# A change to a kernel

A Trainium2 kernel in Tile for eight cores. Each change is traced through the code before it is run; then its result is given, and at the end why.

## The inputs

From the reference program:

~~~python
D_MODEL = 1024
BATCH = 1
SEQ = 1024
DEPTH = 1
RET_HEADS = 4
RET_DK = 128
RET_DV = 256
RET_CHUNK = 128
GLA_HEADS = 4
GLA_DK = 128
GLA_DV = 256
GLA_RANK = 16
GLA_TAU = 16.0
GLA_LOG_GATE_MIN = -1.0
GLA_CHUNK = 64
SWA_Q_HEADS = 16
SWA_KV_HEADS = 4
SWA_HEAD_DIM = 64
SWA_WINDOW = 128
N_BRANCH = 3
BRANCH_WIDTH = RET_HEADS * RET_DV
D_FF = -(-8 * D_MODEL // (3 * 256)) * 256
NORM_EPS = 1e-6
GN_EPS = 1e-5
IN_SPLITS = (
    RET_HEADS * RET_DK, RET_HEADS * RET_DK, RET_HEADS * RET_DV, RET_HEADS * RET_DV,
    GLA_HEADS * GLA_DK, GLA_HEADS * GLA_DK, GLA_HEADS * GLA_DV, GLA_HEADS * GLA_DV, GLA_RANK,
    SWA_Q_HEADS * SWA_HEAD_DIM, SWA_KV_HEADS * SWA_HEAD_DIM, SWA_KV_HEADS * SWA_HEAD_DIM,
    N_BRANCH * D_MODEL,
)
D_IN = sum(IN_SPLITS)
kernel_name = "hybrid_retnet_gla_swa_gated_block"
_drawn_inputs = setup_float32
def setup_float32(seed: int = 0) -> dict:
    key = jax.random.key(0)
    ks = jax.random.split(key, 17)
    f32 = jnp.float32
    def nrm(k, shape, scale):
        return jax.random.normal(k, shape, f32) * scale
    def gain(k, n):
        return 1.0 + nrm(k, (DEPTH, n), 0.05)
    return {
        'x': nrm(ks[0], (BATCH, SEQ, D_MODEL), 1.0),
        'norm_mix_pre': gain(ks[1], D_MODEL),
        'norm_mix_post': gain(ks[2], D_MODEL),
        'w_in': nrm(ks[3], (DEPTH, D_MODEL, D_IN), D_MODEL ** -0.5),
        'ret_norm_w': gain(ks[4], RET_HEADS * RET_DV),
        'ret_norm_b': nrm(ks[5], (DEPTH, RET_HEADS * RET_DV), 0.02),
        'gla_w_alpha2': nrm(ks[6], (DEPTH, GLA_RANK, GLA_HEADS * GLA_DK), GLA_RANK ** -0.5),
        'gla_b_alpha': nrm(ks[7], (DEPTH, GLA_HEADS * GLA_DK), 0.1),
        'gla_norm_w': gain(ks[8], GLA_HEADS * GLA_DV),
        'attn_sinks': nrm(ks[9], (DEPTH, SWA_Q_HEADS), 0.5),
        'w_branch': nrm(ks[10], (DEPTH, N_BRANCH, BRANCH_WIDTH, D_MODEL), BRANCH_WIDTH ** -0.5),
        'w_out': nrm(ks[11], (DEPTH, D_MODEL, D_MODEL), D_MODEL ** -0.5),
        'norm_ffn_pre': gain(ks[12], D_MODEL),
        'norm_ffn_post': gain(ks[13], D_MODEL),
        'ffn_w_gate': nrm(ks[14], (DEPTH, D_MODEL, D_FF), D_MODEL ** -0.5),
        'ffn_w_up': nrm(ks[15], (DEPTH, D_MODEL, D_FF), D_MODEL ** -0.5),
        'ffn_w_down': nrm(ks[16], (DEPTH, D_FF, D_MODEL), D_FF ** -0.5),
    }
def setup_float32(seed=0):
    import zlib
    import numpy as np
    out = dict(_drawn_inputs(seed))
    spreads = {}
    factors = {'ret_norm_b': 4.897, 'attn_sinks': 3.247}
    for name, (base, spread) in spreads.items():
        noise = np.random.default_rng([zlib.crc32(name.encode()), seed]).standard_normal(out[name].shape)
        drawn = base * np.exp(spread * noise) if base else spread * noise
        out[name] = __import__('jax').numpy.asarray(drawn.astype(out[name].dtype))
    for name, factor in factors.items():
        out[name] = (out[name] * factor).astype(out[name].dtype)
    return out
def setup_inputs():
    return {k: jnp.asarray(v).astype(jnp.bfloat16) for k, v in setup_float32(0).items()}
~~~

## The kernel

This version passes the check below. Parts that the changes do not touch are left out, as marked.

~~~python
import math
import concourse.bass as bass
from concourse import mybir
from concourse.replica_groups import get_cc_xor_peer_info
F32 = mybir.dt.float32
BF16 = mybir.dt.bfloat16
I32 = mybir.dt.int32
U8 = mybir.dt.int8
ACT = mybir.ActivationFunctionType
ALU = mybir.AluOpType
AX = mybir.AxisListType
S = 1024
D = 1024
NT = 8
KD = 8
DFF = 2816
NF = DFF // 128
NEG = -1.0e30
GROUP = [list(range(8))]
C_GQ, C_GA, C_SQ, C_SK, C_GATE = 3072, 6144, 6160, 7184, 7696
KB = 1024
Z1 = 87 * KB
Z2 = 127 * KB
ZT = 177 * KB
TOP = 208 * KB - 160
OFF = {}
def _lay(start, items):
    for name, kb in items:
        OFF[name] = int(start)
        start += kb * KB
    return int(start)
_e = _lay(0, [("wbr0", 16), ("wbr2", 16), ("wbr1", 16), ("wout", 16), ("rcvg", 6), ("rcvs", 2),
              ("rcvl", 4), ("fin0", 0.5), ("fin1", 0.5), ("fin2", 0.5), ("fin3", 0.5), ("xo0", 1), ("xo1", 1), ("wpost_e", 1), ("wpre2_e", 1), ("wpre2T", 0.03125), ("wpostT", 0.03125),
              ("scratch", 0.03125), ("wpost2_b", 2), ("ident", 0.25), ("ones", 0.25), ("mhalf", 0.03125),
              ("eps4", 0.03125), ("eps1", 0.03125), ("rq", 0.5), ("rb", 0.25)])
assert _e <= Z1
_lay(OFF["wout"], [("xn0", 1), ("xn1", 1)] + [(f"ho{i}", 0.5) for i in range(4)])
_lay(OFF["wbr1"], [("za", 4), ("zm", 4), ("bcum", 4), ("junka", 2), ("junkv", 2)])
_e = _lay(Z1, [(f"hT{i}", 4) for i in range(4)] + [("wqk", 4), ("wvg", 8), ("wsq", 2), ("wskv", 3.25), ("wgt", 6), ("setup", 0.5)])
assert _e <= Z2
_e = _lay(Z2, [("vt", 4), ("ga_t", 4), ("gb_t", 4), ("sdec", 4), ("edec", 4), ("einv", 4),
               ("L", 8), ("P", 8), ("smask", 2), ("bias", 2), ("AT", 2), ("cmask", 0.5),
               ("sqz", 4), ("sv", 1), ("ob", 2), ("gaT", 2), ("qdT", 2), ("kiT", 2), ("skT", 2),
               ("msgg", 6), ("msgs", 2), ("lnw", 1.5), ("w_tmp", 1), ("dist", 1), ("dist_i", 1),
               ("ones_u", 0.5), ("w_eff", 1), ("b_eff", 0.5), ("th", 1), ("gs", 1)])
SMALL0, SMALL1 = _e, TOP
assert _e < TOP, _e
_lay(OFF["edec"], [("msgl", 4)])
_lay(OFF["AT"], [("wpre", 0.25)])
_lay(OFF["wout"], [("PT", 4)])
_lay(OFF["smask"], [("kit", 2)])
_lay(OFF["gaT"], [("y", 2)])
_lay(OFF["lnw"], [("st", 2)])
_e = _lay(Z1, [(f"w{a}{i}", 8 if i < 5 else 4) for i in range(6) for a in "gu"])
assert _e <= ZT
_lay(OFF["wg0"], [(f"every{i}", 3.5) for i in range(4)])
_lay(0, [(f"wd{i}", 8) for i in range(6)])
_e = _lay(ZT, [("mT", 2), ("ms", 4), ("mm2", 4), ("yw", 4), ("xoT", 2), ("x1T", 2), ("x1f", 2), ("h2T", 2),
               ("hid", 5.5), ("sg", 2), ("n3", 0.0625)])
assert _e <= TOP, _e
_lay(OFF["yw"], [("ywT", 2), ("x1wT", 2)])
def input_shard_spec():
    head = ("core_b", "hbm")
# ... lines 64 to 72 left out
def kernel(tc, ins, outs):
    nc = tc.nc
    out = outs[0]
    pid_sp = nc.sync.partition_id()
    pid_dve = nc.vector.partition_id()
    x = ins["x"][0]
    w_in = ins["w_in"][0].rearrange("(k p) c -> p k c", p=128)
# ... lines 80 to 82 left out
    ):
        small = [SMALL0]
        seen = {}
        def kt(shape, dt, name, bufs=1):
            free = math.prod(shape[1:]) * mybir.dt.size(dt)
            off = OFF.get(name, seen.get(name))
            if off is None:
                off = seen[name] = small[0]
                small[0] += -(-free // 32) * 32 * bufs
                assert small[0] <= SMALL1, (name, small[0])
            return keep.tile(shape, dt, name=name, tag=name, bufs=bufs, offset=off)
        def bank(shape, dt=F32, name="mm", tag="mm", bufs=8):
            return psp.tile(shape, dt, name=name, tag=tag, bufs=bufs)
        wbr = [None, None, None]
        ident = kt([128, 128], BF16, "ident")
        mhalf = kt([128, 8], F32, "mhalf")
        ones = kt([128, 128], BF16, "ones")
        eps4 = kt([128, 1], F32, "eps4")
        eps1 = kt([128, 1], F32, "eps1")
# ... lines 102 to 105 left out
        rcvl = kt([128, 8, 2, 128], BF16, "rcvl")
        xo = [kt([128, 512], BF16, f"xo{h}") for h in range(2)]
        wpostT = kt([128, KD], BF16, "wpostT")
        wpre2T = kt([128, KD], BF16, "wpre2T")
        wpost2_b = kt([128, D], BF16, "wpost2_b")
        hT = [kt([128, NT, 2, 128], BF16, f"hT{i}") for i in range(4)]
        def h_tile(k, t):
            return hT[k // 2][:, t, k % 2, :]
        def h_half(k, half):
            return hT[k // 2][:, half * 4 : half * 4 + 4, k % 2, :]
        ET = mybir.EngineType
        with (
            tc.manual_schedule(engines={ET.PE, ET.Activation, ET.DVE, ET.Pool, ET.SP}),
            tc.collective(
                replica_groups=GROUP,
                shared_outs=[rcvg[:], rcvs[:], rcvl[:]] + [piece[:] for piece in hT], sems=7,
            ) as cc,
        ):
            for h in range(2):
                nc.sync.dma_start(out=xo[h][:], in_=x[:, h * 512 : (h + 1) * 512])
            wpre = kt([KD, 128], BF16, "wpre")
            nc.sync.dma_start(
                out=wpre[:], in_=ins["norm_mix_pre"][0].rearrange("(k p) -> k p", p=128)
            )
            wskv = kt([128, KD, 208], BF16, "wskv")
            kv_off = (pid_sp // 2) * 64
            nc.sync.dma_start(out=wskv[:, :, 192:208], in_=w_in[:, :, C_GA : C_GA + 16])
            nc.sync.dma_start(
                out=wskv[:, :, 128:192], in_=w_in[:, :, bass.ds(C_SK + 256 + kv_off, 64)]
            )
            nc.sync.dma_start(out=wskv[:, :, 0:64], in_=w_in[:, :, bass.ds(C_SK + kv_off, 64)])
            alpha2 = kt([16, 128], BF16, "alpha2")
            nc.sync.dma_start(out=alpha2[:], in_=ins["gla_w_alpha2"][0])
            balpha = kt([128, 1], BF16, "balpha")
            nc.sync.dma_start(out=balpha[:], in_=ins["gla_b_alpha"].rearrange("o p -> p o"))
            sink = kt([128, 2], BF16, "sink")
            nc.sync.dma_start(out=sink[:], in_=ins["attn_sinks"][0:1, :].to_broadcast([128, 2]))
            wsq = kt([128, KD, 128], BF16, "wsq")
            nc.sync.dma_start(out=wsq[:], in_=w_in[:, :, bass.ds(C_SQ + pid_sp * 128, 128)])
            def after(ins, sent):
                tc.add_manual_dep(
                    ins.ins, sent.name,
                    mybir.DependencyInfo(
                        mybir.DependencyClass.Sync, mybir.DependencyReason.DATA
                    ),
                    reason="bulk loads behind the messages",
                )
            ones_f = kt([128, 128], BF16, "setup")
            nc.gpsimd.memset(ones_f[:], 1.0)
            nc.gpsimd.memset(mhalf[:], -0.5)
            nc.gpsimd.affine_select(
                out=ident[:], in_=ones_f[:], pattern=[[-1, 128]],
                compare_op=ALU.is_equal, fill=0.0, base=0, channel_multiplier=1,
            )
            scratch = kt([128, 1], F32, "scratch")
            tc.keep_in_program_order(nc.scalar.activation(scratch[:], ident[:, 0:1], ACT.Sqrt))
            smask = kt([128, NT, 128], BF16, "smask")
            nc.vector.memset(smask[:], 1.0)
            nc.vector.memset(smask[:, :, 0:1], 0.0)
            sv = kt([128, NT, 64], BF16, "sv")
            tab = kt([128, 7, 8], F32, "tab")
            nc.gpsimd.memset(tab[:], 0.0)
            nc.gpsimd.memset(tab[:, 0, 0:4], 1.0)
            nc.gpsimd.memset(tab[:, 1, 4:8], 1.0)
            nc.gpsimd.memset(tab[:, 3, 0:4], 1e-5)
            nc.gpsimd.memset(tab[:, 6, 0:4], 1e30)
            nc.gpsimd.memset(tab[:, 3, 4:8], 1e-6)
            rx = kt([128, 8], F32, "ssx")
            jk = kt([128, 512], BF16, "junka")
            nc.scalar.activation(jk[:], xo[0][:], ACT.Square, accum_out=rx[:, 0:1])
            jk = kt([128, 512], BF16, "junkv")
            nc.vector.scalar_tensor_tensor(
                out=jk[:], in0=xo[1][:], scalar=1.0, in1=xo[1][:], op0=ALU.mult, op1=ALU.mult,
                accum_out=rx[:, 1:2],
            )
            nc.gpsimd.tensor_scalar(rx[:, 2:3], rx[:, 0:1], 1.0 / D, 1e-6, ALU.mult, ALU.add)
# ... lines 182 to 228 left out
            for i, nm in enumerate(("ret_norm_w", "ret_norm_b", "gla_norm_w")):
                nc.sync.dma_start(out=lnw[:, i, :], in_=ins[nm][0:1, :].to_broadcast([128, 256]))
            base_sp = (pid_sp // 4) * 3072 + (pid_sp % 4) * 128
            wqk = kt([128, KD, 2, 128], BF16, "wqk")
            for a in (1, 0):
                nc.sync.dma_start(
                    out=wqk[:, :, a, :], in_=w_in[:, :, bass.ds(base_sp + 512 * a, 128)]
                )
            wgt = kt([128, KD, 3, 128], BF16, "wgt")
            nc.sync.dma_start(
                out=wgt[:].rearrange("p k n c -> p k (n c)"),
                in_=w_in[:, :, bass.ds(C_GATE + pid_sp * 384, 384)],
            )
            def proj(lhs_of_k, half, m=128):
                ps = bank([m, 512])
                for k in range(KD):
                    nc.tensor.matmul(
                        ps[:].rearrange("p (a c) -> p a c", a=4), lhsT=lhs_of_k(k),
                        rhs=h_half(k, half), start=(k == 0), stop=(k == KD - 1),
                    )
                return slice(half * 512, (half + 1) * 512), ps
            for _ in range(14):
                nc.tensor.matmul(warm[:], lhsT=ident[:], rhs=smask[:, 0:4, :], start=True, stop=True)
            nc.gpsimd.tensor_copy(wskv[:, :, 64:128], wskv[:, :, 0:64])
            vps = [bank([128, 4, 80]) for _ in range(2)]
            qps = [bank([128, 4, 128]) for _ in range(2)]
            kps = [bank([128, 4, 128]) for _ in range(2)]
            gat = kt([128, NT, 16], BF16, "gat")
            gaT = kt([16, S], BF16, "gaT")
            for i in range(4):
                ks = (2 * i, 2 * i + 1)
                for half in range(2):
                    for j in range(4):
                        for k in ks:
                            nc.tensor.matmul(
                                vps[half][:, j, :], lhsT=h_tile(k, half * 4 + j),
                                rhs=wskv[:, k, 128:208], start=(k == 0 and j == 0),
                                stop=(k == KD - 1 and j == 3),
                            )
                    if i == 3:
                        ts = slice(half * 4, half * 4 + 4)
                        nc.vector.tensor_copy(gat[:, ts, :], vps[half][:, :, 64:80])
                        nc.scalar.copy(sv[:, ts, :], vps[half][:, :, 0:64])
                for pss, w in ((kps, wskv), (qps, wsq)):
                    for half in range(2):
                        for k in ks:
                            nc.tensor.matmul(
                                pss[half][:], lhsT=w[:, k, 0:128], rhs=h_half(k, half),
                                start=(k == 0), stop=(k == KD - 1),
                            )
                    if i == 3 and w is wskv:
                        pst = bank([16, S], BF16)
                        for t in range(NT):
                            nc.tensor.transpose(
                                pst[:, t * 128 : (t + 1) * 128], gat[:, t, :], ident[:]
                            )
                        nc.vector.tensor_copy(gaT[:], pst[:])
            nc.gpsimd.memset(ones[:], 1.0 / D)
            nc.gpsimd.memset(eps4[:], 4e-6)
            nc.gpsimd.memset(eps1[:], 1e-6)
            sqz = kt([128, 2, S], BF16, "sqz")
            nc.gpsimd.memset(sqz[:], 0.0)
            for h in range(4):
                nc.gpsimd.memset(tab[:, 2, h : h + 1], 16.0 * math.log1p(-(2.0 ** (-5 - h))))
            for q in range(16):
                nc.gpsimd.memset(
                    tab[:, 4 + q % 2, q // 2 : q // 2 + 1], -(2.0 ** (-8.0 * (q + 1) / 16))
                )
            cst = kt([128, 7], F32, "cst")
            nc.vector.tensor_copy(
                cst[:], tab[:, :, bass.ds(pid_dve, 1)].rearrange("p a o -> p (a o)")
            )
            sel_ret, sel_gla, zcap, eps_h = (cst[:, i : i + 1] for i in range(4))
            zoff = kt([128, 1], F32, "zoff")
            nc.gpsimd.tensor_copy(zoff[:], balpha[:])
            nc.gpsimd.tensor_add(zoff[:], zoff[:], cst[:, 6:7])
            nsel_ret = kt([128, 1], F32, "nsel_ret")
            nc.gpsimd.tensor_scalar_mul(nsel_ret[:], sel_ret, -1.0)
# ... lines 307 to 319 left out
            nc.gpsimd.affine_select(
                out=bias[:], in_=bias[:], pattern=[[0, 2], [1, 256]],
                compare_op=ALU.is_ge, fill=NEG, base=-1, channel_multiplier=-1,
            )
            sink_f = kt([128, 2], F32, "sink_f")
            nc.gpsimd.tensor_copy(sink_f[:], sink[:])
            w_eff = kt([128, 256], BF16, "w_eff")
            b_eff = kt([128, 256], BF16, "b_eff")
            w_tmp = kt([128, 256], F32, "w_tmp")
            nc.gpsimd.tensor_scalar_mul(w_tmp[:], lnw[:, 0, :], hsel[:, 0:1])
            nc.gpsimd.tensor_scalar_mul(b_eff[:], lnw[:, 1, :], hsel[:, 0:1])
            cmask = kt([128, 4, 128], U8, "cmask")
            ones_u = kt([128, 4, 128], U8, "ones_u")
            nc.gpsimd.memset(ones_u[:], 1)
            nc.gpsimd.affine_select(
                out=cmask[:], in_=ones_u[:], pattern=[[0, 4], [1, 128]],
                compare_op=ALU.is_ge, fill=0.0, base=0, channel_multiplier=-1,
            )
            AT = kt([128, NT, 128], BF16, "AT")
            nc.gpsimd.memset(AT[:], 0.0)
            def load_branch(n):
                wbr[n] = kt([128, KD, D], BF16, f"wbr{n}")
                nc.sync.dma_start(
                    out=wbr[n][:], in_=ins["w_branch"][0, n].rearrange("(k p) d -> p k d", p=128)
                )
            load_branch(2)
            load_branch(0)
            skT = kt([128, S], BF16, "skT")
            for half in range(2):
                sl = slice(half * 512, (half + 1) * 512)
                ps = qps[half][:].rearrange("p a c -> p (a c)")
                nc.scalar.mul(sqz[0:64, 0, sl], ps[0:64, :], 0.125)
                nc.scalar.mul(sqz[64:128, 1, sl], ps[64:128, :], 0.125)
                nc.vector.tensor_copy(skT[:, sl], kps[half][:].rearrange("p a c -> p (a c)"))
            za = kt([128, S], F32, "za")
            zm = kt([128, S], F32, "zm")
            for half in range(2):
                ps = bank([128, 512])
                sl = slice(half * 512, (half + 1) * 512)
                nc.tensor.matmul(ps[:], lhsT=alpha2[:], rhs=gaT[:, sl], start=True, stop=True)
                nc.scalar.activation(za[:, sl], ps[:], ACT.Abs, bias=zoff[:])
                nc.vector.tensor_scalar(zm[:, sl], ps[:], zoff[:], zcap, ALU.add, ALU.min)
            nc.scalar.activation(za[:], za[:], ACT.Exp, scale=-1.0)
            nc.scalar.activation(za[:], za[:], ACT.Ln, bias=1.0)
            nc.vector.scalar_tensor_tensor(
                out=w_eff[:], in0=lnw[:, 2, :], scalar=hsel[:, 1:2], in1=w_tmp[:],
                op0=ALU.mult, op1=ALU.add,
            )
            vt = kt([128, NT, 256], BF16, "vt")
            ga_t = kt([128, NT, 256], BF16, "ga_t")
            gb_t = kt([128, NT, 256], BF16, "gb_t")
            def vg_proj(t):
                ps = bank([128, 2, 256])
                for k in range(KD):
                    nc.tensor.matmul(
                        ps[:].rearrange("p a c -> p (a c)"),
                        lhsT=h_tile(k, t),
                        rhs=wvg[:, k, :, :].rearrange("p a c -> p (a c)"),
                        start=(k == 0), stop=(k == KD - 1),
                    )
                return ps
            def vg_out(t, ps):
                nc.scalar.copy(vt[:, t, :], ps[:, 0, :])
                th = kt([128, 256], BF16, "th", bufs=2)
                nc.scalar.activation(th[:], ps[:, 1, :], ACT.Tanh, scale=0.5)
                gs = kt([128, 256], BF16, "gs", bufs=2)
                nc.vector.scalar_tensor_tensor(
                    out=gs[:], in0=th[:], scalar=1.0, in1=ps[:, 1, :],
                    op0=ALU.add, op1=ALU.mult,
                )
                nc.gpsimd.tensor_mul(ga_t[:, t, :], gs[:], w_eff[:])
                nc.gpsimd.tensor_mul(gb_t[:, t, :], gs[:], b_eff[:])
            class Window:
                def __init__(self, g):
                    self.g = g
                def scores(self):
                    g = self.g
                    self.L = kt([128, 8, 256], F32, "L")
                    self.P = kt([128, 8, 256], BF16, "P", bufs=2)
                    self.mx, self.nm, self.sm, self.es = (
                        kt([128, 8], F32, f"sw_{v}", bufs=2) for v in ("mx", "nm", "sm", "es")
                    )
                    for j in range(4):
                        n = g * 4 + j
                        k0 = 0 if n > 0 else 128
                        ps = bank([128, 2, 256])
                        for a in range(2):
                            nc.tensor.matmul(
                                ps[:, a, k0:], lhsT=sqz[:, a, n * 128 : (n + 1) * 128],
                                rhs=skT[:, (n - 1) * 128 + k0 : (n + 1) * 128],
                                start=True, stop=True,
                            )
                        for a in range(2):
                            i = 2 * j + a
                            nc.vector.tensor_tensor_reduce(
                                out=self.L[:, i, k0:], in0=ps[:, a, k0:], in1=bias[:, a, k0:],
                                scale=1.0, scalar=sink_f[:, a : a + 1], op0=ALU.add, op1=ALU.max,
                                accum_out=self.mx[:, i : i + 1],
                            )
                    nc.vector.tensor_scalar_mul(self.nm[:], self.mx[:], -1.0)
                    nc.vector.tensor_sub(
                        self.es[:].rearrange("p (j a) -> p j a", a=2),
                        sink_f[:].unsqueeze(1).to_broadcast([128, 4, 2]),
                        self.mx[:].rearrange("p (j a) -> p j a", a=2),
                    )
                def exps(self, lo, hi):
                    for i in range(lo, hi):
                        k0 = 0 if self.g * 4 + i // 2 > 0 else 128
                        nc.scalar.activation(
                            self.P[:, i, k0:], self.L[:, i, k0:], ACT.Exp,
                            bias=self.nm[:, i : i + 1], accum_out=self.sm[:, i : i + 1],
                        )
                    if hi == 8:
                        nc.scalar.activation(self.es[:], self.es[:], ACT.Exp)
                def flip(self):
                    g = self.g
                    self.PT = kt([128, 8, 2, 128], BF16, "PT")
                    for j2 in range(2):
                        pt = bank([128, 4, 2, 128], BF16)
                        for i2 in range(4):
                            i = j2 * 4 + i2
                            for kb in range(2):
                                if g * 4 + i // 2 > 0 or kb == 1:
                                    nc.tensor.transpose(
                                        pt[:, i2, kb, :], self.P[:, i, kb * 128 : (kb + 1) * 128],
                                        ident[:],
                                    )
                        if g == 0 and j2 == 0:
                            nc.scalar.copy(self.PT[:, 0:2, 1, :], pt[:, 0:2, 1, :])
                            nc.scalar.copy(self.PT[:, 2:4, :, :], pt[:, 2:4, :, :])
                        else:
                            nc.scalar.copy(self.PT[:, j2 * 4 : j2 * 4 + 4, :, :], pt[:])
                def values(self):
                    g = self.g
                    po = bank([128, 8, 64])
                    for i in range(8):
                        n = g * 4 + i // 2
                        for kb in range(0 if n > 0 else 1, 2):
                            nc.tensor.matmul(
                                po[:, i, :], lhsT=self.PT[:, i, kb, :], rhs=sv[:, n - 1 + kb, :],
                                start=(kb == 0 or n == 0), stop=(kb == 1),
                            )
                    nc.vector.tensor_add(self.sm[:], self.sm[:], self.es[:])
                    nc.vector.reciprocal(self.sm[:], self.sm[:])
                    self.ob = kt([128, 8, 64], BF16, "ob", bufs=2)
                    nc.vector.tensor_mul(
                        self.ob[:], po[:], self.sm[:].unsqueeze(2).to_broadcast([128, 8, 64])
                    )
                def emit(self):
                    pt = bank([128, 4, 128], BF16)
                    for j in range(4):
                        nc.tensor.transpose(
                            pt[:, j, :],
                            self.ob[:, 2 * j : 2 * j + 2, :].rearrange("p a d -> p (a d)"), ident[:],
                        )
                    nc.scalar.copy(msgs[:, self.g * 4 : (self.g + 1) * 4, :], pt[:])
            w0, w1 = Window(0), Window(1)
            w0.scores()
            v0 = vg_proj(0)
            nc.vector.tensor_sub(zm[:], zm[:], za[:])
            nc.vector.tensor_scalar(zm[:], zm[:], 1.0 / 16.0, -1.0, ALU.mult, ALU.max)
            bcum = kt([128, NT, 128], F32, "bcum")
            bflat = bcum[:].rearrange("p n c -> p (n c)")
            nc.vector.tensor_tensor_scan(
                out=bflat, data0=smask[:].rearrange("p n c -> p (n c)"),
                data1=zm[:], initial=0.0, op0=ALU.mult, op1=ALU.add,
            )
            mid = kt([128, NT], F32, "mid")
            nc.vector.tensor_copy(mid[:], bcum[:, :, 63])
            nc.vector.tensor_sub(
                bcum[:], bcum[:], mid[:].unsqueeze(2).to_broadcast([128, NT, 128])
            )
            fs = kt([128, NT], F32, "fs")
            nc.vector.tensor_add(fs[:, 0:7], bcum[:, 0:7, 127], mid[:, 1:8])
            w0.exps(0, 4)
            vg_out(0, v0)
            v1 = vg_proj(1)
            w0.exps(4, 8)
            vg_out(1, v1)
            v2 = vg_proj(2)
            vg_out(2, v2)
            edec = kt([128, S], F32, "edec")
            einv = kt([128, S], F32, "einv")
            nc.scalar.activation(einv[:], bflat, ACT.Exp, scale=-1.0)
            v3 = vg_proj(3)
            vg_out(3, v3)
            v4 = vg_proj(4)
            w0.flip()
            nc.scalar.activation(edec[:], bflat, ACT.Exp)
            nc.scalar.activation(fs[:, 0:7], fs[:, 0:7], ACT.Exp)
            w1.scores()
            vg_out(4, v4)
            v5 = vg_proj(5)
            vg_out(5, v5)
            kiT = kt([128, S], BF16, "kiT")
            qdT = kt([128, S], BF16, "qdT")
            def k_proj(half):
                sl, ps = proj(lambda k: wqk[:, k, 1, :], half)
                nc.vector.tensor_mul(kiT[:, sl], ps[:], einv[:, sl])
            def q_proj(half):
                sl, ps = proj(lambda k: wqk[:, k, 0, :], half)
                nc.vector.scalar_tensor_tensor(
                    out=qdT[:, sl], in0=ps[:], scalar=128.0 ** -0.5, in1=edec[:, sl],
                    op0=ALU.mult, op1=ALU.mult,
                )
            k_proj(0)
# ... lines 526 to 540 left out
            def flip_k():
                pst = bank([128, NT, 128], BF16)
                for c in range(NT):
                    nc.tensor.transpose(pst[:, c, :], kiT[:, c * 128 : (c + 1) * 128], ident[:])
                nc.vector.tensor_copy(kit[:], pst[:])
            def intra(g):
                ps = bank([128, 4, 128])
                for j in range(4):
                    sl = slice((g * 4 + j) * 128, (g * 4 + j + 1) * 128)
                    nc.tensor.matmul(
                        ps[:, j, :], lhsT=kiT[:, sl], rhs=qdT[:, sl], start=True, stop=True
                    )
                nc.vector.copy_predicated(AT[:, g * 4 : (g + 1) * 4, :], cmask[:], ps[:])
            def state(c):
                ps = bank([128, 256])
                nc.tensor.matmul(ps[:], lhsT=kit[:, c, :], rhs=vt[:, c, :], start=True, stop=True)
                st = kt([128, 256], F32, "st", bufs=2)
                if c == 0:
                    nc.vector.tensor_copy(st[:], ps[:])
                else:
                    nc.vector.scalar_tensor_tensor(
                        out=st[:], in0=lin["st"][:], scalar=fs[:, c - 1 : c], in1=ps[:],
                        op0=ALU.mult, op1=ALU.add,
                    )
                lin["st"] = st
                nc.scalar.activation(sdec[:, c + 1, :], st[:], ACT.Copy, scale=fs[:, c : c + 1])
            def out_mm(g):
                lin[g] = bank([128, 2, 256])
                for j in range(2):
                    c = 2 * g + j
                    ps = lin[g][:, j, :]
                    nc.tensor.matmul(
                        ps, lhsT=AT[:, c, :], rhs=vt[:, c, :], start=True, stop=(c == 0)
                    )
                    if c > 0:
                        nc.tensor.matmul(
                            ps, lhsT=qdT[:, c * 128 : (c + 1) * 128], rhs=sdec[:, c, :],
                            start=False, stop=True,
                        )
                for j in range(2):
                    c = 2 * g + j
                    nc.vector.bn_stats(st6[:, c, :], lin[g][:, j, :])
                for j in range(2):
                    c = 2 * g + j
                    nc.vector.bn_aggr(mv[:, c, :], st6[:, c, :])
                head_stats(g)
# ... lines 587 to 613 left out
            def head_gate(g):
                for j in range(2):
                    c, y = 2 * g + j, lin["y", g][j]
                    nc.vector.tensor_mul(y[:], y[:], ga_t[:, c, :])
                for j in range(2):
                    c, y = 2 * g + j, lin["y", g][j]
                    nc.vector.tensor_add(y[:], y[:], gb_t[:, c, :])
            def head_flip(g):
# ... lines 622 to 627 left out
                nc.scalar.copy(msgl[:, 2 * g : 2 * g + 2, :, :], tp[:])
            def gates(n, half):
                _, ps = proj(lambda k: wgt[:, k, n, :], half)
                nc.scalar.activation(
                    msgg[:, half * 4 : (half + 1) * 4, n, :],
                    ps[:].rearrange("p (a c) -> p a c", a=4), ACT.Tanh, scale=0.5,
                )
            FG = [(0, 4), (4, 4), (8, 4), (12, 4), (16, 4), (20, 2)]
# ... lines 636 to 639 left out
            def load_ffn(i):
                f0, nf = FG[i]
                for d, v_, a in ((wg, vg, "g"), (wu, vu, "u")):
                    d[i] = kt([128, KD, nf * 128], BF16, f"w{a}{i}")
                    yield nc.sync.dma_start(out=d[i][:], in_=v_[:, :, f0 * 128 : (f0 + nf) * 128])
            def load_down(i):
                f0, nf = FG[i]
                wd[i] = kt([128, nf, D], BF16, f"wd{i}")
                return nc.sync.dma_start(out=wd[i][:], in_=vd[:, f0 : f0 + nf, :])
            load_branch(1)
            flip_k()
            w1.flip()
            intra(0)
            v = vg_proj(6)
            state(0)
            w1.values()
            state(1)
            vg_out(6, v)
            v = vg_proj(7)
            state(2)
            w1.emit()
            intra(1)
            vg_out(7, v)
            wout = kt([128, KD, D], BF16, "wout")
            nc.sync.dma_start(
                out=wout[:], in_=ins["w_out"][0].rearrange("(k p) d -> p k d", p=128)
            )
            incs = cc.remote_dma_broadcast_einops(
                rcvs[:], msgs[:], remote_sem=cc.sems[1], rearrange="R p S t -> S p R t"
            )
            sent = nc.cur_bb.bb.instructions[-1]
            state(3)
            out_mm(0)
            after(
                nc.sync.dma_start(
                    out=wpost2_b[:], in_=ins["norm_ffn_post"][0:1, :].to_broadcast([128, D])
                ),
                sent,
            )
            for tl, nm in ((wpostT, "norm_mix_post"), (wpre2T, "norm_ffn_pre")):
                nc.sync.dma_start(out=tl[:], in_=ins[nm][0].rearrange("(k p) -> p k", p=128))
            list(load_ffn(4))
            load_1 = load_ffn(1)
# ... lines 683 to 721 left out
        with tc.manual_schedule(engines={ET.PE, ET.Activation, ET.DVE, ET.Pool}):
# ... lines 723 to 725 left out
            HT = 64
# ... lines 727 to 745 left out
            def gated(n, ps, dbs, sl, dst):
                nc.vector.scalar_tensor_tensor(
                    out=dst, in0=rcvg[:, n * 8 + dbs.start : n * 8 + dbs.stop, sl], scalar=1.0,
                    in1=ps, op0=ALU.add, op1=ALU.mult,
                )
            def product(n, row, dbs):
# ... lines 752 to 755 left out
                def gate():
                    gated(n, ps[:], dbs, row.sl, mm2[:])
                def add():
                    if n == 0:
                        nc.gpsimd.tensor_add(ms[at], ms[at], mm2[:])
                    else:
                        nc.vector.tensor_add(mT[at], ms[at], mm2[:])
                return gate, add
            class Row:
                def __init__(self, a):
                    self.a, self.sl = a, halves[a]
# ... lines 767 to 776 left out
                def square(self, src):
                    self.sq = kt([128, KD, HT], BF16, "sg", bufs=2)
                    nc.scalar.activation(self.sq[:], src, ACT.Square)
# ... lines 780 to 788 left out
                def rstd(self):
                    self.r = kt([128, HT], BF16, "rb", bufs=2)
                    with nc.allow_low_precision(reason="scales a bf16 row"):
                        nc.vector.reciprocal(self.r[:], self.q[:])
                def normed(self, out, x, n):
                    nc.vector.tensor_mul(
                        out, x, self.r[:].unsqueeze(1).to_broadcast([128, n, HT])
                    )
                def weigh(self):
                    self.square(self.y[:])
                    self.yw = kt([128, KD, HT], BF16, "ywT", bufs=2)
                    nc.vector.tensor_mul(self.yw[:], self.y[:], wpost_e[:])
                def residual(self):
                    x1 = x1T[:, :, self.sl]
                    self.rstd()
                    self.normed(self.yw[:], self.yw[:], KD)
                    nc.vector.tensor_add(x1, self.yw[:], xoT[:, :, self.sl])
                    self.square(x1)
                def weigh2(self):
                    self.x1w = kt([128, KD, HT], BF16, "x1wT", bufs=2)
                    nc.vector.tensor_mul(self.x1w[:], x1T[:, :, self.sl], wpre2_e[:])
                def finish(self):
                    self.rstd()
                    for ks in (lo4, hi4):
                        self.normed(h2T[:, ks, self.sl], self.x1w[:, ks, :], 4)
# ... lines 814 to 848 left out
            class Group:
                def __init__(self, i, sl=slice(0, 128)):
                    self.i, self.sl, self.n = i, sl, sl.stop - sl.start
                    self.p = {}
# ... lines 853 to 939 left out
            def weigh(w):
                for (lo, hi), ps in zip(cuts, pieces):
                    yield lambda: nc.vector.tensor_mul(yw[:, lo:hi], ps, w[:, lo:hi])
# ... lines 943 to 977 left out
~~~

## The check

Each version is built for the chip and then run in the instruction-level simulator with its race detector on. The run must end, and the outputs must be finite and agree with the reference within bounds. A version can fail by a data race, a semaphore race, a deadlock, NaN or inf, wrong values, a read of memory that it has not written, or a refusal by the build. The simulator fills memory that was never written with NaN and refuses most reads of bytes that still belong to an earlier tile. Tile gives a tile its slot at its first write; tiles of one tag take their slots in the order in which the code first writes them, while other ready work may be reordered; a deadlock over slots is found when the kernel is built.

## Change 1, to the kernel above

~~~diff
--- before.py
+++ after.py
@@ -35,14 +35,14 @@
               ("eps4", 0.03125), ("eps1", 0.03125), ("rq", 0.5), ("rb", 0.25)])
 assert _e <= Z1
 _lay(OFF["wout"], [("xn0", 1), ("xn1", 1)] + [(f"ho{i}", 0.5) for i in range(4)])
-_lay(OFF["wbr1"], [("za", 4), ("zm", 4), ("bcum", 4), ("junka", 2), ("junkv", 2)])
+_lay(OFF["wbr1"], [("zm", 4), ("bcum", 4), ("junka", 2), ("junkv", 2)])
 _e = _lay(Z1, [(f"hT{i}", 4) for i in range(4)] + [("wqk", 4), ("wvg", 8), ("wsq", 2), ("wskv", 3.25), ("wgt", 6), ("setup", 0.5)])
 assert _e <= Z2
 _e = _lay(Z2, [("vt", 4), ("ga_t", 4), ("gb_t", 4), ("sdec", 4), ("edec", 4), ("einv", 4),
                ("L", 8), ("P", 8), ("smask", 2), ("bias", 2), ("AT", 2), ("cmask", 0.5),
-               ("sqz", 4), ("sv", 1), ("ob", 2), ("gaT", 2), ("qdT", 2), ("kiT", 2), ("skT", 2),
+               ("sqT", 2), ("sqpad", 1), ("sv", 1), ("ob", 2), ("gaT", 2), ("qdT", 2), ("kiT", 2), ("skT", 2),
                ("msgg", 6), ("msgs", 2), ("lnw", 1.5), ("w_tmp", 1), ("dist", 1), ("dist_i", 1),
-               ("ones_u", 0.5), ("w_eff", 1), ("b_eff", 0.5), ("th", 1), ("gs", 1)])
+               ("ones_u", 0.5), ("w_eff", 1), ("b_eff", 0.5), ("th", 2), ("gs", 1)])
 SMALL0, SMALL1 = _e, TOP
 assert _e < TOP, _e
 _lay(OFF["edec"], [("msgl", 4)])
@@ -122,26 +122,26 @@
             ) as cc,
         ):
             for h in range(2):
-                nc.sync.dma_start(out=xo[h][:], in_=x[:, h * 512 : (h + 1) * 512])
+                nc.scalar.dma_start(out=xo[h][:], in_=x[:, h * 512 : (h + 1) * 512])
             wpre = kt([KD, 128], BF16, "wpre")
-            nc.sync.dma_start(
+            nc.scalar.dma_start(
                 out=wpre[:], in_=ins["norm_mix_pre"][0].rearrange("(k p) -> k p", p=128)
             )
             wskv = kt([128, KD, 208], BF16, "wskv")
             kv_off = (pid_sp // 2) * 64
-            nc.sync.dma_start(out=wskv[:, :, 192:208], in_=w_in[:, :, C_GA : C_GA + 16])
             nc.sync.dma_start(
                 out=wskv[:, :, 128:192], in_=w_in[:, :, bass.ds(C_SK + 256 + kv_off, 64)]
             )
             nc.sync.dma_start(out=wskv[:, :, 0:64], in_=w_in[:, :, bass.ds(C_SK + kv_off, 64)])
+            nc.sync.dma_start(out=wskv[:, :, 192:208], in_=w_in[:, :, C_GA : C_GA + 16])
+            wsq = kt([128, KD, 128], BF16, "wsq")
+            nc.sync.dma_start(out=wsq[:], in_=w_in[:, :, bass.ds(C_SQ + pid_sp * 128, 128)])
             alpha2 = kt([16, 128], BF16, "alpha2")
             nc.sync.dma_start(out=alpha2[:], in_=ins["gla_w_alpha2"][0])
             balpha = kt([128, 1], BF16, "balpha")
             nc.sync.dma_start(out=balpha[:], in_=ins["gla_b_alpha"].rearrange("o p -> p o"))
             sink = kt([128, 2], BF16, "sink")
             nc.sync.dma_start(out=sink[:], in_=ins["attn_sinks"][0:1, :].to_broadcast([128, 2]))
-            wsq = kt([128, KD, 128], BF16, "wsq")
-            nc.sync.dma_start(out=wsq[:], in_=w_in[:, :, bass.ds(C_SQ + pid_sp * 128, 128)])
             def after(ins, sent):
                 tc.add_manual_dep(
                     ins.ins, sent.name,
@@ -158,7 +158,7 @@
                 compare_op=ALU.is_equal, fill=0.0, base=0, channel_multiplier=1,
             )
             scratch = kt([128, 1], F32, "scratch")
-            tc.keep_in_program_order(nc.scalar.activation(scratch[:], ident[:, 0:1], ACT.Sqrt))
+            nc.scalar.activation(scratch[:], ident[:, 0:1], ACT.Sqrt)
             smask = kt([128, NT, 128], BF16, "smask")
             nc.vector.memset(smask[:], 1.0)
             nc.vector.memset(smask[:, :, 0:1], 0.0)
@@ -247,14 +247,67 @@
                         rhs=h_half(k, half), start=(k == 0), stop=(k == KD - 1),
                     )
                 return slice(half * 512, (half + 1) * 512), ps
-            for _ in range(14):
+            for _ in range(6):
                 nc.tensor.matmul(warm[:], lhsT=ident[:], rhs=smask[:, 0:4, :], start=True, stop=True)
             nc.gpsimd.tensor_copy(wskv[:, :, 64:128], wskv[:, :, 0:64])
+            nc.gpsimd.memset(ones[:], 1.0 / D)
+            nc.gpsimd.memset(eps4[:], 4e-6)
+            nc.gpsimd.memset(eps1[:], 1e-6)
+            for h in range(4):
+                nc.gpsimd.memset(tab[:, 2, h : h + 1], math.log1p(-(2.0 ** (-5 - h))))
+            for q in range(16):
+                nc.gpsimd.memset(
+                    tab[:, 4 + q % 2, q // 2 : q // 2 + 1], -(2.0 ** (-8.0 * (q + 1) / 16))
+                )
+            cst = kt([128, 7], F32, "cst")
+            nc.vector.tensor_copy(
+                cst[:], tab[:, :, bass.ds(pid_dve, 1)].rearrange("p a o -> p (a o)")
+            )
+            sel_ret, sel_gla, zcap, eps_h = (cst[:, i : i + 1] for i in range(4))
+            zoff = kt([128, 1], F32, "zoff")
+            nc.gpsimd.tensor_copy(zoff[:], balpha[:])
+            nc.gpsimd.tensor_add(zoff[:], zoff[:], cst[:, 6:7])
+            nsel_ret = kt([128, 1], F32, "nsel_ret")
+            nc.gpsimd.tensor_scalar_mul(nsel_ret[:], sel_ret, -1.0)
+            hsel = kt([128, 2], F32, "hsel")
+            nc.gpsimd.tensor_scalar_mul(hsel[:], cst[:, 0:2], 0.5)
+            dist_i = kt([128, 256], I32, "dist_i")
+            nc.gpsimd.iota(dist_i[:], pattern=[[-1, 256]], base=128, channel_multiplier=1)
+            dist = kt([128, 256], F32, "dist")
+            nc.gpsimd.tensor_copy(dist[:], dist_i[:])
+            bias = kt([128, 2, 256], F32, "bias")
+            for a in range(2):
+                nc.gpsimd.tensor_scalar_mul(bias[:, a, :], dist[:], cst[:, 4 + a : 5 + a])
+            nc.gpsimd.affine_select(
+                out=bias[:], in_=bias[:], pattern=[[0, 2], [-1, 256]],
+                compare_op=ALU.is_ge, fill=NEG, base=128, channel_multiplier=1,
+            )
+            nc.gpsimd.affine_select(
+                out=bias[:], in_=bias[:], pattern=[[0, 2], [1, 256]],
+                compare_op=ALU.is_ge, fill=NEG, base=-1, channel_multiplier=-1,
+            )
+            sink_f = kt([128, 2], F32, "sink_f")
+            nc.gpsimd.tensor_copy(sink_f[:], sink[:])
+            w_eff = kt([128, 256], BF16, "w_eff")
+            b_eff = kt([128, 256], BF16, "b_eff")
+            w_tmp = kt([128, 256], F32, "w_tmp")
+            nc.gpsimd.tensor_scalar_mul(w_tmp[:], lnw[:, 0, :], hsel[:, 0:1])
+            nc.gpsimd.tensor_scalar_mul(b_eff[:], lnw[:, 1, :], hsel[:, 0:1])
+            cmask = kt([128, 4, 128], U8, "cmask")
+            ones_u = kt([128, 4, 128], U8, "ones_u")
+            nc.gpsimd.memset(ones_u[:], 1)
+            nc.gpsimd.affine_select(
+                out=cmask[:], in_=ones_u[:], pattern=[[0, 4], [1, 128]],
+                compare_op=ALU.is_ge, fill=0.0, base=0, channel_multiplier=-1,
+            )
+            AT = kt([128, NT, 128], BF16, "AT")
+            nc.gpsimd.memset(AT[:], 0.0)
             vps = [bank([128, 4, 80]) for _ in range(2)]
             qps = [bank([128, 4, 128]) for _ in range(2)]
             kps = [bank([128, 4, 128]) for _ in range(2)]
             gat = kt([128, NT, 16], BF16, "gat")
             gaT = kt([16, S], BF16, "gaT")
+            skT = kt([128, S], BF16, "skT")
             for i in range(4):
                 ks = (2 * i, 2 * i + 1)
                 for half in range(2):
@@ -277,66 +330,17 @@
                                 start=(k == 0), stop=(k == KD - 1),
                             )
                     if i == 3 and w is wskv:
+                        for half in range(2):
+                            nc.vector.tensor_copy(
+                                skT[:, half * 512 : (half + 1) * 512],
+                                kps[half][:].rearrange("p a c -> p (a c)"),
+                            )
                         pst = bank([16, S], BF16)
                         for t in range(NT):
                             nc.tensor.transpose(
                                 pst[:, t * 128 : (t + 1) * 128], gat[:, t, :], ident[:]
                             )
                         nc.vector.tensor_copy(gaT[:], pst[:])
-            nc.gpsimd.memset(ones[:], 1.0 / D)
-            nc.gpsimd.memset(eps4[:], 4e-6)
-            nc.gpsimd.memset(eps1[:], 1e-6)
-            sqz = kt([128, 2, S], BF16, "sqz")
-            nc.gpsimd.memset(sqz[:], 0.0)
-            for h in range(4):
-                nc.gpsimd.memset(tab[:, 2, h : h + 1], 16.0 * math.log1p(-(2.0 ** (-5 - h))))
-            for q in range(16):
-                nc.gpsimd.memset(
-                    tab[:, 4 + q % 2, q // 2 : q // 2 + 1], -(2.0 ** (-8.0 * (q + 1) / 16))
-                )
-            cst = kt([128, 7], F32, "cst")
-            nc.vector.tensor_copy(
-                cst[:], tab[:, :, bass.ds(pid_dve, 1)].rearrange("p a o -> p (a o)")
-            )
-            sel_ret, sel_gla, zcap, eps_h = (cst[:, i : i + 1] for i in range(4))
-            zoff = kt([128, 1], F32, "zoff")
-            nc.gpsimd.tensor_copy(zoff[:], balpha[:])
-            nc.gpsimd.tensor_add(zoff[:], zoff[:], cst[:, 6:7])
-            nsel_ret = kt([128, 1], F32, "nsel_ret")
-            nc.gpsimd.tensor_scalar_mul(nsel_ret[:], sel_ret, -1.0)
-            hsel = kt([128, 2], F32, "hsel")
-            nc.gpsimd.tensor_scalar_mul(hsel[:], cst[:, 0:2], 0.5)
-            dist_i = kt([128, 256], I32, "dist_i")
-            nc.gpsimd.iota(dist_i[:], pattern=[[-1, 256]], base=128, channel_multiplier=1)
-            dist = kt([128, 256], F32, "dist")
-            nc.gpsimd.tensor_copy(dist[:], dist_i[:])
-            bias = kt([128, 2, 256], F32, "bias")
-            for a in range(2):
-                nc.gpsimd.tensor_scalar_mul(bias[:, a, :], dist[:], cst[:, 4 + a : 5 + a])
-            nc.gpsimd.affine_select(
-                out=bias[:], in_=bias[:], pattern=[[0, 2], [-1, 256]],
-                compare_op=ALU.is_ge, fill=NEG, base=128, channel_multiplier=1,
-            )
-            nc.gpsimd.affine_select(
-                out=bias[:], in_=bias[:], pattern=[[0, 2], [1, 256]],
-                compare_op=ALU.is_ge, fill=NEG, base=-1, channel_multiplier=-1,
-            )
-            sink_f = kt([128, 2], F32, "sink_f")
-            nc.gpsimd.tensor_copy(sink_f[:], sink[:])
-            w_eff = kt([128, 256], BF16, "w_eff")
-            b_eff = kt([128, 256], BF16, "b_eff")
-            w_tmp = kt([128, 256], F32, "w_tmp")
-            nc.gpsimd.tensor_scalar_mul(w_tmp[:], lnw[:, 0, :], hsel[:, 0:1])
-            nc.gpsimd.tensor_scalar_mul(b_eff[:], lnw[:, 1, :], hsel[:, 0:1])
-            cmask = kt([128, 4, 128], U8, "cmask")
-            ones_u = kt([128, 4, 128], U8, "ones_u")
-            nc.gpsimd.memset(ones_u[:], 1)
-            nc.gpsimd.affine_select(
-                out=cmask[:], in_=ones_u[:], pattern=[[0, 4], [1, 128]],
-                compare_op=ALU.is_ge, fill=0.0, base=0, channel_multiplier=-1,
-            )
-            AT = kt([128, NT, 128], BF16, "AT")
-            nc.gpsimd.memset(AT[:], 0.0)
             def load_branch(n):
                 wbr[n] = kt([128, KD, D], BF16, f"wbr{n}")
                 nc.sync.dma_start(
@@ -344,23 +348,19 @@
                 )
             load_branch(2)
             load_branch(0)
-            skT = kt([128, S], BF16, "skT")
+            sqT = kt([128, S], BF16, "sqT")
             for half in range(2):
                 sl = slice(half * 512, (half + 1) * 512)
                 ps = qps[half][:].rearrange("p a c -> p (a c)")
-                nc.scalar.mul(sqz[0:64, 0, sl], ps[0:64, :], 0.125)
-                nc.scalar.mul(sqz[64:128, 1, sl], ps[64:128, :], 0.125)
-                nc.vector.tensor_copy(skT[:, sl], kps[half][:].rearrange("p a c -> p (a c)"))
-            za = kt([128, S], F32, "za")
+                nc.scalar.mul(sqT[:, sl], ps, 0.125)
             zm = kt([128, S], F32, "zm")
             for half in range(2):
                 ps = bank([128, 512])
                 sl = slice(half * 512, (half + 1) * 512)
                 nc.tensor.matmul(ps[:], lhsT=alpha2[:], rhs=gaT[:, sl], start=True, stop=True)
-                nc.scalar.activation(za[:, sl], ps[:], ACT.Abs, bias=zoff[:])
-                nc.vector.tensor_scalar(zm[:, sl], ps[:], zoff[:], zcap, ALU.add, ALU.min)
-            nc.scalar.activation(za[:], za[:], ACT.Exp, scale=-1.0)
-            nc.scalar.activation(za[:], za[:], ACT.Ln, bias=1.0)
+                nc.vector.tensor_scalar(zm[:, sl], ps[:], zoff[:], -16.0, ALU.add, ALU.max)
+            nc.scalar.activation(zm[:], zm[:], ACT.Exp, scale=-1.0)
+            nc.scalar.activation(zm[:], zm[:], ACT.Ln, bias=1.0)
             nc.vector.scalar_tensor_tensor(
                 out=w_eff[:], in0=lnw[:, 2, :], scalar=hsel[:, 1:2], in1=w_tmp[:],
                 op0=ALU.mult, op1=ALU.add,
@@ -380,7 +380,7 @@
                 return ps
             def vg_out(t, ps):
                 nc.scalar.copy(vt[:, t, :], ps[:, 0, :])
-                th = kt([128, 256], BF16, "th", bufs=2)
+                th = kt([128, 256], BF16, "th", bufs=4)
                 nc.scalar.activation(th[:], ps[:, 1, :], ACT.Tanh, scale=0.5)
                 gs = kt([128, 256], BF16, "gs", bufs=2)
                 nc.vector.scalar_tensor_tensor(
@@ -405,8 +405,8 @@
                         ps = bank([128, 2, 256])
                         for a in range(2):
                             nc.tensor.matmul(
-                                ps[:, a, k0:], lhsT=sqz[:, a, n * 128 : (n + 1) * 128],
-                                rhs=skT[:, (n - 1) * 128 + k0 : (n + 1) * 128],
+                                ps[:, a, k0:], lhsT=sqT[a * 64 : a * 64 + 64, n * 128 : (n + 1) * 128],
+                                rhs=skT[a * 64 : a * 64 + 64, (n - 1) * 128 + k0 : (n + 1) * 128],
                                 start=True, stop=True,
                             )
                         for a in range(2):
@@ -476,8 +476,7 @@
             w0, w1 = Window(0), Window(1)
             w0.scores()
             v0 = vg_proj(0)
-            nc.vector.tensor_sub(zm[:], zm[:], za[:])
-            nc.vector.tensor_scalar(zm[:], zm[:], 1.0 / 16.0, -1.0, ALU.mult, ALU.max)
+            nc.vector.tensor_scalar(zm[:], zm[:], -1.0 / 16.0, zcap, ALU.mult, ALU.min)
             bcum = kt([128, NT, 128], F32, "bcum")
             bflat = bcum[:].rearrange("p n c -> p (n c)")
             nc.vector.tensor_tensor_scan(
@@ -509,8 +508,6 @@
             nc.scalar.activation(fs[:, 0:7], fs[:, 0:7], ACT.Exp)
             w1.scores()
             vg_out(4, v4)
-            v5 = vg_proj(5)
-            vg_out(5, v5)
             kiT = kt([128, S], BF16, "kiT")
             qdT = kt([128, S], BF16, "qdT")
             def k_proj(half):
@@ -650,26 +647,28 @@
             flip_k()
             w1.flip()
             intra(0)
-            v = vg_proj(6)
+            v = vg_proj(5)
             state(0)
             w1.values()
             state(1)
-            vg_out(6, v)
-            v = vg_proj(7)
+            vg_out(5, v)
+            v = vg_proj(6)
             state(2)
             w1.emit()
             intra(1)
-            vg_out(7, v)
+            vg_out(6, v)
             wout = kt([128, KD, D], BF16, "wout")
             nc.sync.dma_start(
                 out=wout[:], in_=ins["w_out"][0].rearrange("(k p) d -> p k d", p=128)
             )
+            v = vg_proj(7)
             incs = cc.remote_dma_broadcast_einops(
                 rcvs[:], msgs[:], remote_sem=cc.sems[1], rearrange="R p S t -> S p R t"
             )
             sent = nc.cur_bb.bb.instructions[-1]
             state(3)
             out_mm(0)
+            vg_out(7, v)
             after(
                 nc.sync.dma_start(
                     out=wpost2_b[:], in_=ins["norm_ffn_post"][0:1, :].to_broadcast([128, D])
~~~

### Trace

1. Hunks in diff order.
 - Layout: `za` leaves the `wbr1` overlay, `sqz` (4 KiB) becomes `sqT` (2) plus `sqpad` (1), and `th` grows from 1 to 2.
 - Loads: `xo` and `wpre` move to `nc.scalar.dma_start`; the `wskv` pieces and `wsq` are reordered on sync.
 - `keep_in_program_order` is dropped around the Sqrt on `scratch`.
 - Warm matmuls go from 14 to 6.
 - The setup block (`ones` to `AT`) moves ahead of the projections; `tab[:, 2]` loses its factor 16; the `sqz` memset goes.
 - The `skT` copies move into the projection loop.
 - `sqz` becomes `sqT`; the `za`/`zm` gate arithmetic becomes one `zm` chain.
 - `th` gets `bufs=4`.
 - Score matmuls take 64-partition operands.
 - `vg_proj(5)` to `vg_proj(7)` and their `vg_out` calls move later.

2. Layout. In Z2 the old `sqz` took 173.5 to 177.5 KiB. Now `sqT` is 173.5 to 175.5, `sqpad` 175.5 to 176.5, `sv` starts at 176.5, and names from there to `th` move down 1 KiB. `th` is 202 to 204 and `gs` stays at 204. The change is 4-3=1 saved and 1 spent, so `_e` is unchanged. `th` needs 256*2*4 = 2048 bytes, exactly its room. The overlays `y`, `st`, `kit` and `wpre` are placed relative to names, so they move with them. `sqpad` has no tile and no reader.

3. `wbr1` overlay: `zm` 0 to 4, `bcum` 4 to 8, `junka` 8 to 10, `junkv` 10 to 12 KiB, all inside 16 and disjoint. `load_branch(1)` still comes after the printed readers of `bcum`, `einv`, `edec` and `fs` among them.

4. Do the ACT-issued loads lose an order? Each `xo[h]` has one writer and is read by a Square on ACT and `scalar_tensor_tensor` on DVE; the DMA's semaphore orders both under Tile. The Trainium skill's DMA page lists loads from SP or ACT as HWDGE, so the issuer is legal. In `wskv` the three DMAs write columns 0:64, 128:192 and 192:208, and `wskv[:, :, 64:128]` comes from gpsimd; all 208 columns still have writers before the matmuls. `scratch` has no printed reader, so its order carries no data.

5. Moved setup. Does anything read before its writer? `tab` is zeroed earlier, then rows 2, 4 and 5 are filled before the `cst` copy. `zoff` and `sink_f` read `balpha` and `sink`, whose DMAs are above. `lnw` loads are issued above on sync. `AT` overlays `wpre`; the lines using `wpre` are left out (182 to 228), but the move remains after them. DVE waits for gpsimd at `cst`, and gpsimd then waits for `cst`; the chain gpsimd memsets, `cst`, `zoff` is acyclic. The final `wskv` copy precedes this block on gpsimd and needs only its load.

6. `skT`. At `i == 3` and `w is wskv`, both `kps` groups have had k=7 with stop. The inner `for half` finishes before the qps loop sets `half` again. Columns 0:512 and 512:1024 are both written. The rows 64 to 127 duplicate rows 0 to 63 through the `wskv` copy. Banks: `vps`, `qps`, `kps` are six, with `warm` and `pst` at most eight live.

7. Gate values. GLA core: row 6 and row 2 are 0, so zm = max(z, -16), then ln(1+exp(-zm)), times -1/16, min 0. At z = -16 this gives about -1, the old clamp at -1; at z = 0 it gives -0.0433, equal to the old (0 - 0.693)/16. Retention core, head 0: zoff is about 1e30, exp(-1e30) = 0, ln 1 = 0, and min(-0, log1p(-1/32)) = -0.0317, the old 16*log1p/16. The largest exp is 8.9e6, finite. One pointer and one immediate scalar in `tensor_scalar`: the skill makes an immediate fp32 whatever the other scalar's dtype, and `zoff` and `zcap` are fp32.

8. Score matmuls. Operand coverage first: `sqT` rows are all written by `nc.scalar.mul(sqT[:, sl], ps, 0.125)`. For g=0, j=0: k0=128, rhs columns 0:128. For n=3: columns 256:512. For n=7: 768:1024. lhsT and rhs both start at partition 0 or both at 64, so the contraction is the correct head without zero padding. The values are the same as before.

9. Where do the two outputs go? `ps = bank([128, 2, 256])` is 2*256*4 = 2048 bytes, exactly one bank. At j=1 the a=0 matmul uses rows 0 to 63 and writes bytes 0 to 1023; the a=1 matmul uses rows 64 to 127 and writes bytes 1024 to 2047. Both cover all four quadrants of the bank. Before, both had 128 rows of `sqz`, so they occupied the same full array rows and ran one after the other.

10. Is there an order now? The row position follows the operands' start partition, so a=0 is at row 0 and a=1 at row 64. The skill's TensorE page says matmuls on distinct row groups run concurrently, starting about 4 ns apart. The PSUM page says different row tiles must not access one bank at the same time, that software must synchronize them, and that such writes raise the collision. Disjoint columns do not help. Between the a=0 and a=1 instructions there is nothing: both are on PE, the `tensor_tensor_reduce` reads follow both, and Tile gives two TensorE instructions in one tile queue order only, which does not cover row tiles. The question stays open and becomes a finding: an unordered pair of writes into one bank, eight times per core (four j for each of g=0 and g=1).

11. Remaining: `vg_proj(5)` to `(7)`. `hT` and `wvg` are still read before `list(load_ffn(4))`, whose targets are 151 to 167 KiB, not `hT` (87 to 103) or `wvg` (107 to 115). `vt[:, 5]` and `vt[:, 6]` are written before `state(3)`; `vt[:, 7]` after `out_mm(0)`, which reads only c=0 and 1. The held bank of `vg_proj(7)` spans `state(3)` and `out_mm(0)`, far from eight. Later uses of chunk 7 are in lines left out, but follow these.

12. Weighing. Layout, gate arithmetic, moved setup and the deferred projections close. The row-tile pair in `Window.scores` does not: same bank, same quadrants, different row groups, no wait. It arises on every schedule, because the two matmuls are neighbours in the PE queue, and it is met at `w0.scores()`. The forecast is a PSUM bank conflict between the a=0 and a=1 matmuls.

Verdict before the run: it fails with a data race (chance of passing: 21 in 100).

### Result

The version failed with a data race.

~~~text
concourse.bass_interp.WorkerRaceCondition: Worker process crashed during simulation: 1 (exit code 1), 2 (exit code 1), 3 (exit code 1), 6 (exit code 1), 7 (exit code 1)
Worker 1 raised bass_rust.PsumBankConflict: PSUM bank conflict (core 0): PE WRITE(mm_439) and the earlier PE WRITE(mm_439) both use PSUM bank 2, partitions 0-31, and nothing orders them: the earlier instruction is PE instruction #252 and engine PE is only synchronized with PE instructions through #242. PSUM collision: two Tensor Engine matmuls from different row tiles (stationary operands at SBUF partitions 0 and 64, tiling mode 64x128) write the same PSUM bank quadrant (partitions 0-127 and 0-127) without ordering. The PE array runs different row tiles of one tiling mode concurrently; on trn2 [cut]
Prior Instruction I-440 :  PE Matmult out=[dt.float32@mm_439_set+128:[[512, 128], [1, 128]]] in=[dt.bfloat16@skT_300_set:[[1024, 64], [1, 128]], dt.bfloat16@sqT_417_set:[[1024, 64], [1, 128]]] start_tensor_calc=True stop_tensor_calc=True tile_size=(64, 128) tile_position=(0, 0) ldweights=False  layer=timed_kernel
Current Instruction I-441 :  PE Matmult out=[dt.float32@mm_439_set+384:[[512, 128], [1, 128]]] in=[dt.bfloat16@skT_300_set+65536:[[1024, 64], [1, 128]], dt.bfloat16@sqT_417_set+65536:[[1024, 64], [1, 128]]] start_tensor_calc=True stop_tensor_calc=True tile_size=(64, 128) tile_position=(64, 0) ldweights=False  update:S[PE_88]+=2 layer=timed_kernel
Prior Instruction Traceback:
File "kernel.py", line 477, in kernel
w0.scores()
File "kernel.py", line 407, in scores
nc.tensor.matmul(
~~~

## Trying a fix

Steps 9 and 10 found this fault: `mm_439` is the `ps` of `w0.scores()`, I-440 is a=0 at tile position (0, 0), and I-441 is a=1 at (64, 0), both in bank 2. A repair can give each row tile its own bank; four banks per call still suffice.

~~~diff
--- before.py
+++ after.py
@@ -400,21 +400,25 @@
                         kt([128, 8], F32, f"sw_{v}", bufs=2) for v in ("mx", "nm", "sm", "es")
                     )
-                    for j in range(4):
-                        n = g * 4 + j
-                        k0 = 0 if n > 0 else 128
-                        ps = bank([128, 2, 256])
-                        for a in range(2):
-                            nc.tensor.matmul(
-                                ps[:, a, k0:], lhsT=sqT[a * 64 : a * 64 + 64, n * 128 : (n + 1) * 128],
-                                rhs=skT[a * 64 : a * 64 + 64, (n - 1) * 128 + k0 : (n + 1) * 128],
-                                start=True, stop=True,
-                            )
-                        for a in range(2):
-                            i = 2 * j + a
-                            nc.vector.tensor_tensor_reduce(
-                                out=self.L[:, i, k0:], in0=ps[:, a, k0:], in1=bias[:, a, k0:],
-                                scale=1.0, scalar=sink_f[:, a : a + 1], op0=ALU.add, op1=ALU.max,
-                                accum_out=self.mx[:, i : i + 1],
-                            )
+                    for j0 in (0, 2):
+                        pair = [bank([128, 2, 256]) for _ in range(2)]
+                        for j in (j0, j0 + 1):
+                            n = g * 4 + j
+                            k0 = 0 if n > 0 else 128
+                            for a in range(2):
+                                nc.tensor.matmul(
+                                    pair[a][:, j - j0, k0:],
+                                    lhsT=sqT[a * 64 : a * 64 + 64, n * 128 : (n + 1) * 128],
+                                    rhs=skT[a * 64 : a * 64 + 64, (n - 1) * 128 + k0 : (n + 1) * 128],
+                                    start=True, stop=True,
+                                )
+                        for j in (j0, j0 + 1):
+                            k0 = 0 if g * 4 + j > 0 else 128
+                            for a in range(2):
+                                i = 2 * j + a
+                                nc.vector.tensor_tensor_reduce(
+                                    out=self.L[:, i, k0:], in0=pair[a][:, j - j0, k0:], in1=bias[:, a, k0:],
+                                    scale=1.0, scalar=sink_f[:, a : a + 1], op0=ALU.add, op1=ALU.max,
+                                    accum_out=self.mx[:, i : i + 1],
+                                )
                     nc.vector.tensor_scalar_mul(self.nm[:], self.mx[:], -1.0)
                     nc.vector.tensor_sub(
~~~

Each bank now takes two matmuls of one row tile, for two values of j, in queue order, and the reads follow both. A call still takes four banks, so with `v4` held across `w1.scores()` the slot count matches the old one; two are now filled together. Columns and the `k0` cut for n=0 are unchanged. The remaining risk is a second fault in the moved setup or the deferred projections, which the early stop may have hidden. Chance of passing: 86 in 100.

The patched version passed the check.

The run confirms that one bank per row tile cures the fault, in simulation and not on a chip, with the 64-partition operands kept and no wait added on PE between the row tiles. In the patched code the reads of one `j` come after the matmuls of both values of `j`, which share the two banks. Separate banks were one repair and not the only one: a wait that orders the two row tiles would also have cured the fault. The patch covers `w0` and `w1`; no other printed matmuls split their operands so. The other hunks were not tested alone.

## Why change 1 failed

The rule comes from the skill's PSUM page: two TensorE writes from different row tiles must not access one bank at the same time, and software has to order them. Queue order is enough within a row tile, but not between different row tiles of one tiling mode that write one bank and quadrant. Before the change, the 128-row `sqz`, zero outside each head's half, put both matmuls on the full array. A chip would be harmed: the skill measures error 1004 at 4 or more fp32 columns per matmul.

The trace in hindsight. The forecast was right, by the right cause; steps 9 and 10 decided it and hold. Step 4 names both readers for each `xo[h]`; in the printed code the Square reads `xo[0]` and the `scalar_tensor_tensor` reads `xo[1]`, which changes nothing in its conclusion. Step 2 overstates one harmless point: `kit` and `wpre` sit on `smask` and `AT`, which lie before `sqz`, so those two overlays do not move. Step 6's count of live banks and step 11's later uses of chunk 7 rested partly on left-out lines. The failing run settles the row-tile question. The patched version keeps the other hunks and passed, so in simulation nothing in the layout, the gate arithmetic, the moved setup or the deferred projections fails the check.

To carry over. When matmuls' operands are cut from all 128 partitions to slices that fall in different row tiles of one tiling mode, as those starting at 0 and 64 do here, check that the row tiles' outputs lie in different PSUM banks or quadrants, or that a wait or an explicit drain orders them; disjoint columns of one bank and quadrant are not enough.
